# A change to a kernel

A Trainium2 kernel in Tile. Each change is traced through the code before it is run; then its result is given, and at the end why.

## The inputs

From the reference program:

~~~python
D_MODEL = 1024
BATCH = 1
SEQ = 1024
DEPTH = 2
N_MIXERS = 2
CONV_WIDTH = 3
HEAD_DIM = 64
N_Q_HEADS = D_MODEL // HEAD_DIM
N_KV_HEADS = 4
GROUP = N_Q_HEADS // N_KV_HEADS
WINDOW = 128
BLOCK = 128
D_FF = ((8 * D_MODEL // 3 + 255) // 256) * 256
QKV_WIDTH = (N_Q_HEADS + 2 * N_KV_HEADS) * HEAD_DIM
N_CONV_LAYERS = (DEPTH + 1) // 2
N_ATTN_LAYERS = DEPTH // 2
EPS = 1e-6
kernel_name = "hybrid_shortconv_swa_sink_alibi_swiglu"
_drawn_inputs = setup_inputs
def setup_inputs(seed: int = 0) -> dict:
    key = jax.random.key(seed)
    ks = jax.random.split(key, 14)
    f32 = jnp.float32
    d = D_MODEL
    def w(k, shape, fan_in):
        return jax.random.normal(k, shape, f32) * (fan_in ** -0.5)
    return {
        "x": jax.random.normal(ks[0], (BATCH, SEQ, d), f32),
        "conv_w_in": w(ks[1], (N_CONV_LAYERS, d, 3 * d), d),
        "conv_w": w(ks[2], (N_CONV_LAYERS, CONV_WIDTH, d), CONV_WIDTH),
        "conv_w_out": w(ks[3], (N_CONV_LAYERS, d, d), d),
        "attn_w_qkv": w(ks[4], (N_ATTN_LAYERS, d, QKV_WIDTH), d),
        "attn_q_gain": 1.0 + 0.05 * jax.random.normal(ks[5], (N_ATTN_LAYERS, HEAD_DIM), f32),
        "attn_k_gain": 1.0 + 0.05 * jax.random.normal(ks[6], (N_ATTN_LAYERS, HEAD_DIM), f32),
        "attn_sinks": 0.5 * jax.random.normal(ks[7], (N_ATTN_LAYERS, N_Q_HEADS), f32),
        "attn_w_o": w(ks[8], (N_ATTN_LAYERS, N_Q_HEADS * HEAD_DIM, d), N_Q_HEADS * HEAD_DIM),
        "norm_mixer": 1.0 + 0.05 * jax.random.normal(ks[9], (DEPTH, d), f32),
        "norm_ffn": 1.0 + 0.05 * jax.random.normal(ks[10], (DEPTH, d), f32),
        "ffn_w_gate_up": w(ks[11], (DEPTH, d, 2 * D_FF), d),
        "ffn_w_down": w(ks[12], (DEPTH, D_FF, d), D_FF),
    }
def setup_inputs(seed=0):
    import zlib
    import numpy as np
    out = dict(_drawn_inputs(seed))
    spreads = {}
    factors = {'attn_q_gain': 6.288, 'attn_k_gain': 6.275, 'attn_sinks': 200.0}
    for name, (base, spread) in spreads.items():
        noise = np.random.default_rng([zlib.crc32(name.encode()), seed]).standard_normal(out[name].shape)
        drawn = base * np.exp(spread * noise) if base else spread * noise
        out[name] = __import__('jax').numpy.asarray(drawn.astype(out[name].dtype))
    for name, factor in factors.items():
        out[name] = (out[name] * factor).astype(out[name].dtype)
    return out
~~~

## The kernel

This version passes the check below. Parts that the changes do not touch are left out, as marked.

~~~python
import heapq
from collections import deque
from contextlib import ExitStack
from types import SimpleNamespace
import concourse.bass as bass
import concourse.tile as tile
from concourse import mybir
from concourse._compat import with_exitstack
F32 = mybir.dt.float32
F32R = mybir.dt.float32r
AF = mybir.ActivationFunctionType
ALU = mybir.AluOpType
P = 128
# ... lines 14 to 17 left out
HD = 64
NH = 16
DFF = 2816
NF = DFF // P
# ... lines 22 to 48 left out
SUMS = {2: 3, 3: 0, 5: 2, 6: 1}
GROUP = 4
HALF = T // 2
RING = 8
PAIRS = NF // 2
SLOTS = (PAIRS + 1) // 2
MM = 0.2265
LEAD = 13.0
@with_exitstack
def trunk_kernel(ctx: ExitStack, tc: tile.TileContext, xT, small, w_in, w_out, w_qk, w_v, w_o, w_gu, w_dn, out):
# ... lines 59 to 63 left out
    def slot(tag, shape=(P, D), dtype=F32, bufs=1):
        uid[0] += 1
        return sb.tile(list(shape), dtype, tag=tag, name=f"{tag}_{uid[0]}", bufs=bufs)
# ... lines 67 to 71 left out
    def plain(ap):
        return ap.bitcast(F32)
    class Weights:
# ... lines 75 to 84 left out
        def load(self, src, k0, n):
            c = slice(k0 * P, (k0 + n) * P)
            nc.sync.dma_start(self.raw[:, c].rearrange("p (k c) -> p k c", c=P), src)
# ... lines 88 to 94 left out
        def split(self, k0, n, hi_eng, lo_eng):
            c = slice(k0 * P, (k0 + n) * P)
            if self.hi is None:
                self.alloc()
            if hi_eng is act:
                act.copy(self.hi[:, c], self.raw[:, c])
            else:
                hi_eng.tensor_copy(self.hi[:, c], self.raw[:, c])
            lo_eng.tensor_tensor(self.lo[:, c], self.raw[:, c], plain(self.hi)[:, c], ALU.subtract)
    def load_w(src, n, hi_eng=act, lo_eng=dve):
# ... lines 105 to 131 left out
        for _ in gen:
            pass
    def times(out_t, ps, in1):
        for src, c in ps.parts:
# ... lines 136 to 141 left out
        slot(tag, bufs=2)
# ... lines 143 to 146 left out
    X = [slot(f"X{k}") for k in range(NK)]
# ... lines 148 to 176 left out
        act.activation(y, t, AF.Exp, scale=-0.5)
# ... lines 178 to 198 left out
        one = slot("s0", (P, P), F32R)
# ... lines 200 to 217 left out
        for src, c in ps.parts:
# ... lines 219 to 227 left out
    def conv_layer():
# ... lines 229 to 244 left out
        for _ in range(WARM):
# ... lines 246 to 253 left out
        for k in range(NK):
# ... lines 255 to 260 left out
            if k < 2 or k % 2 == 0:
                n = 1 if k < 2 else 2
                for w in (wb, wx, wc):
                    w.split(k, n, act, dve)
            finish_x(0, k, k == 0, hi_eng=dve if k < 2 else act, ss_eng=dve, parts=2 if k == 0 else 1)
# ... lines 266 to 271 left out
        for k in range(0, NK, 2):
            wc1.split(k, 2, act, dve)
        line = Line()
        at = line.at
        line.end = -2 * 18 * MM
# ... lines 277 to 281 left out
        def mean():
# ... lines 283 to 287 left out
            dve.tensor_scalar(r["m"], ps[:, 0:NB], 1.0 / D, EPS, ALU.mult, ALU.add)
            rsqrt(r["r"], r["m"], (P, NB))
        def turn():
            for h in (0, 1):
                rows[h] = bank(("P2", "P3")[h])
# ... lines 293 to 298 stand in the diff
        units, bank_at, ring_granule = tools.units, tools.bank_at, tools.ring_granule
        B, put = operands_of(
            line,
            {
                0: ("A0", "A1"),
                1: ("A2", "A3"),
                2: ("XS2", "XS3"),
# ... lines 306 to 308 left out
                6: ("XS0", "XS1"),
# ... lines 310 to 312 left out
        halves = (lo_half, hi_half)
# ... lines 314 to 319 left out
        in_sums = [tc.dram_tile((4, P, 4 * P), F32, name=f"s0_{u}") for u in range(GROUP)]
        for u in range(GROUP):
            it = {}
            at(-30.0 + u, load_pair, it, f"A{2 + u}", *sources(u))
            at((-9.0, -5.5, 3.5, 6.0)[u], sums_in_place, it, 0, 4)
            at((-6.4, -2.9, 6.1, 8.6)[u], store_sums, it, in_sums[u])
        kept = {name: tc.dram_tile((P, T), F32, name=f"in_{name}") for name in ("b0", "x0", "c0", "c1")}
        def keep(name, ps, tag, t):
            it = {}
            def copy(i):
                if not it:
                    it["x"] = slot(tag)
                act.copy(it["x"][:, halves[i]], ps.half(i))
            at(t, copy, 0)
            at(t + 0.05, copy, 1)
            at(t + 1.3, lambda: nc.sync.dma_start(kept[name], it["x"]))
        def scale(h, m):
            c = halves[h]
            g = cst[:, C_GAIN + m : C_GAIN + m + 1]
            dve.scalar_tensor_tensor(X[m][:, c], X[m][:, c], g, rows[h], ALU.mult, ALU.mult)
        T2 = {}
# ... lines 341 to 344 left out
        def t2(p):
            def get():
                if p // 2 not in T2:
                    T2[p // 2] = slot("WL", (P, 2, HALF), bufs=2)
                return T2[p // 2][:, p % 2]
# ... lines 350 to 378 left out
        for _ in range(3 * NK):
# ... lines 380 to 383 left out
        def taps(j, h, u_of, t):
# ... lines 385 to 390 left out
            def add(s):
                a = max(c.start, s)
                y = Y[j][:, a : c.stop]
                dve.scalar_tensor_tensor(y, u_of()[:, a - s : c.stop - s], w[2 - s], y, ALU.mult, ALU.add)
# ... lines 395 to 400 left out
        def unit_product(u, k, tag, direct):
            kind, j = plan_[u]
            name = {0: "a", 1: "b1", 2: "a", 3: "a", 4: "a", 5: "b", 6: "b" if direct else "b6"}[k]
            get = bank_at(u, name, tag)
            start = k in (0, 1, 5) or k == 6 and not direct
            ops_of = lambda: B[k]
            w1, w2 = sources(u)
            if not direct:
                src = {0: w1[:, 0], 1: w1[:, 1], 4: w2[:, 1]}
                src = src[k] if k in src else in_sums[u][SUMS[k]]
# ... lines 411 to 419 left out
            def sa(i):
                return units[u, "sa"][:, halves[i]]
            def add(x):
                dve.tensor_tensor(x(), get(), x(), ALU.add)
            s3 = lambda: units[u, "s3"]
# ... lines 425 to 428 left out
                def f():
                    units[u, "sa"] = slot(sa_tags[u])
                    act.copy(sa(0), get())
# ... lines 432 to 442 left out
                def f():
                    units[u, "s3"] = slot(f"s{u % 2}", (P, HALF))
                    act.copy(s3(), get())
# ... lines 446 to 454 left out
                def f():
                    if u in (2, 3):
                        units[u, "s3"] = X[2 * u - 2 - 2 * (u == 2)][:, lo_half]
                    else:
                        units[u, "s3"] = slot(f"s{u % 2}", (P, HALF))
                    act.copy(s3(), get())
# ... lines 461 to 489 left out
        def unit_weights(u, t):
            it = {}
            srcs = sources(u)
# ... lines 493 to 498 left out
            def first():
                a, b = (slot("WL", (P, 2, 4 * P), bufs=2) for _ in range(2))
                units[u, "s", 2], units[u, "s", 3], units[u, "s", 5], units[u, "s", 6] = a[:, 0], a[:, 1], b[:, 0], b[:, 1]
                w1, w2 = units[u, "w1"], units[u, "w2"]
# ... lines 503 to 527 left out
        def back(name, tag, t):
            def load():
                R[name] = slot(tag)
                nc.sync.dma_start(R[name], kept[name])
            def mult(h):
# ... lines 533 to 549 left out
        def split_z(j, tag, h, t):
            it = {}
            def hi():
                if z[j] is None:
                    z[j] = pair_slot(tag)
                it["steps"] = split_steps(z[j][:, 0, halves[h]], z[j][:, 1, halves[h]], Y[j][:, halves[h]])
                it["steps"][0]()
            at(t, hi)
            at(t + 0.7, lambda: it["steps"][1]())
        def load_again(m, t):
            def load():
                X[m] = slot(f"X{m}")
                load_x(m)
            at(t, load)
        def lead_in(part):
# ... lines 565 to 572 left out
            tags = ("A0", "A1", "A2", "A3", "A4", "A5", "XS4", "XS5")
# ... lines 574 to 580 left out
                load_again(j, s + again[j])
            return {(0, 0): 4, (0, 1): 4}
        channel_mixer(
            0,
# ... lines 585 to 591 stand in the diff
            lead_in=lead_in,
            slots=(
                ("XS0", "XS1"),
                ("XS2", "XS3"),
                ("XS4", "XS5"),
                ("A0", "A1"),
                ("XS6", "XS7"),
                ("A2", "A3"),
                ("A4", "A5"),
# ... lines 601 to 608 stand in the diff
        def __init__(self):
            self.end = 0.0
            self.parts = []
            self.heap = []
            self.n = 0
        def at(self, t, f, *args):
            self.n += 1
            heapq.heappush(self.heap, (t, self.n, f, args))
        def work(self, n, f, *args):
            self.parts.append((self.end, f, args))
            self.end += n * MM
        def until(self, t):
            while self.heap and self.heap[0][0] <= t + 1e-6:
                _, _, f, args = heapq.heappop(self.heap)
                f(*args)
        def run(self):
            for t, f, args in self.parts:
# ... lines 626 to 628 left out
    def sums_of(a11, a12, a21, a22, s2, s3, s1, s4):
        return [
            lambda: dve.tensor_tensor(s3, a11, a21, ALU.subtract),
            lambda: dve.tensor_tensor(s2, a22, s3, ALU.subtract),
# ... lines 633 to 661 stand in the diff
            nc.sync.dma_start(it["raw"][:, i], w)
    def sums_in_place(it, i=0, n=2):
        raw = it["raw"]
        a11, a12, a21, a22 = raw[:, 0, 0], raw[:, 0, 1], raw[:, 1, 0], raw[:, 1, 1]
        for o, a, b, op in (
            (a11, a11, a21, ALU.subtract),
            (a21, a21, a22, ALU.add),
            (a22, a22, a11, ALU.subtract),
            (a12, a12, a22, ALU.subtract),
        )[i : i + n]:
            dve.tensor_tensor(o, a, b, op)
    def store_sums(it, dst):
        nc.gpsimd.dma_start(dst.rearrange("s p c -> p s c"), it["raw"].rearrange("p w e c -> p (w e) c"))
    def split_steps(out_hi, out_lo, raw, lo_eng=dve):
# ... lines 676 to 681 stand in the diff
        units = {}
        def rooms(tags):
            out_ = []
            for tag in tags:
                if tag in ("WH", "WL"):
                    out_.append(lambda tag=tag: (slot(tag, (P, 2, 4 * P), F32R, bufs=2), tag))
# ... lines 688 to 695 left out
        ring = deque(ring_tags)
# ... lines 697 to 700 left out
        def load_raw(it, src, n):
            raw = slot(("WR", "WH")[raws["n"] % 2], (P, 4 * P), bufs=2)[:, 0 : n * P]
            raws["n"] += 1
            nc.sync.dma_start(raw, src)
            it["raw"] = raw
        def split_granule(it, raw_of, n, room, t, lo_eng=dve):
            def hi():
# ... lines 708 to 710 left out
                it["steps"] = split_steps(w[:, 0, 0 : n * P], w[:, 1, 0 : n * P], raw, lo_eng)
                it["steps"][0]()
            at(t, hi)
            at(t + 0.8, lambda: it["steps"][1]())
        def granule_work(it, n, ops_of, j, bank_of, start, stop):
            for e in range(n):
                def three(e=e):
# ... lines 718 to 720 left out
                    c = slice(e * P, (e + 1) * P)
# ... lines 722 to 726 left out
        def ring_granule(n, ops_of, j, bank_of, start, stop, src=None, raw_of=None, room=None, split=True, lo_eng=dve):
            it = {}
            t = line.end
            if src is not None:
                at(t - LEAD - 7.0, load_raw, it, src, n)
                raw_of = lambda: it["raw"]
            if split:
                split_granule(it, raw_of, n, room or ring_room, t - LEAD, lo_eng)
            granule_work(it, n, ops_of, j, bank_of, start, stop)
            if split and room is None:
                at(line.end, lambda: ring.append(it["tag"]))
            return it
        def bank_at(u, name, tag):
            def get():
                if (u, name) not in units:
                    units[u, name] = bank(tag)
                return units[u, name]
            return get
# ... lines 745 to 750 left out
            split_granule=split_granule,
            granule_work=granule_work,
            ring_granule=ring_granule,
            bank_at=bank_at,
# ... lines 755 to 767 stand in the diff
        return B, put
    def channel_mixer(layer, next_stage, src_of, operands, raw_tags, extra_tags, keep_tags, slots, begin_with=(), first_w=None, line=None, lead_in=None):
        line = line or Line()
        at = line.at
# ... lines 772 to 774 left out
        tail = n_op * 3 * MM
        unit = 12 * MM
        tools = scheme(line, [f"G{(3 + i) % RING}" for i in range(RING)])
        units, rooms, ring, ring_room = tools.units, tools.rooms, tools.ring, tools.ring_room
# ... lines 779 to 781 left out
        def tail_weights(h, m, t):
            it = {}
            c = slice(0, n_op * P)
            if keep_tags is None:
                def load():
                    it["w"] = Weights()
                    it["w"].load(src_of(m), 0, n_op)
                def hi():
                    it["w"].alloc()
                    it["steps"] = split_steps(it["w"].hi[:, c], it["w"].lo[:, c], it["w"].raw[:, c])
                    it["steps"][0]()
                at(t - 14.0, load)
                at(t - 5.2, hi)
                at(t - 4.2, lambda: it["steps"][1]())
# ... lines 796 to 798 left out
            elif h == 0:
                def load():
                    raw = slot("WR", (P, n_op * P), bufs=2)
                    nc.sync.dma_start(raw.rearrange("p (k c) -> p k c", c=P), src_of(m))
                    it["raw"] = raw
                at(t - 9.0, load)
# ... lines 805 to 810 left out
        def tail_part(h, m, ks):
# ... lines 812 to 814 left out
            w, get = tails[h, m]
# ... lines 816 to 825 left out
        def tail_item(h, m, k0=0):
            c = slice(h * HALF, h * HALF + HALF)
            tail_part(h, m, range(k0, n_op))
            get = tails[h, m][1]
            t = line.end
            def square():
# ... lines 832 to 834 left out
                else:
                    units["sq", h, m] = slot(f"G{10 + m % 2}", (P, HALF))
                    act.activation(units["sq", h, m], X[m][:, c], AF.Square)
            at(t + 0.05, lambda: dve.tensor_tensor(X[m][:, c], get(), X[m][:, c], ALU.add))
            at(t + 0.8, square)
            at(t + 0.9, lambda: nc.gpsimd.dma_start(xres[m][:, c], X[m][:, c]))
            if m:
                at(t + 1.6, lambda: dve.tensor_tensor(state["ss", h], state["ss", h], units["sq", h, m], ALU.add))
        B, put = operands_of(line, slots)
        def half_chain(h, t):
# ... lines 845 to 850 left out
            def guess():
                v["m"] = slot("hr_m", (P, NB, 2), bufs=2)[:, 0:4, 0]
                v["r"] = slot("hr_t", (P, NB, 2), bufs=2)[:, 0:4, 0]
                dve.tensor_scalar(v["m"], v["ps"][:, 0:4], 1.0 / D, EPS, ALU.mult, ALU.add)
# ... lines 855 to 863 left out
        def scale(h, m):
            c = slice(h * HALF, h * HALF + HALF)
            g0 = C_GAIN + (1 if layer == 0 else 3) * NK
            g = cst[:, g0 + m : g0 + m + 1]
            dve.scalar_tensor_tensor(X[m][:, c], X[m][:, c], g, units["rows", h], ALU.mult, ALU.mult)
        first_items = {}
        if lead_in is not None:
            first_items = lead_in(tail_part)
        origin = line.end - sum(first_items.values()) * 3 * MM
        begin1 = origin + 8 * tail
        begin2 = origin + 16 * tail
        for h in (0, 1):
            for m in range(NK):
                tail_item(h, m, first_items.get((h, m), 0))
# ... lines 878 to 912 stand in the diff
        for odd in (0, 1):
            if odd and whole:
                t = begin1 + 28.0
            for p in range(4):
                at(t, scale, 0, 2 * p + odd)
                put(odd, p, lambda p=p, odd=odd: X[2 * p + odd][:, lo_half], t + 0.8)
# ... lines 919 to 921 left out
        T2 = {}
        def t_lo(p):
            return X[2 * p][:, lo_half], X[2 * p][:, hi_half], X[2 * p + 1][:, lo_half], X[2 * p + 1][:, hi_half]
        def sum_t1(p):
            b11, b12, b21, b22 = t_lo(p)
            dve.tensor_tensor(b11, b12, b11, ALU.subtract)
        def sum_t2(p):
# ... lines 929 to 941 stand in the diff
            at(t + 1.2, sum_t1, p)
            at(t + 1.8, sum_t2, p)
            put(2, p, lambda p=p: T2[p // 2][:, p % 2], t + 2.4)
            t += 3.2
        t = begin2 + 20.5
        for p in range(4):
            at(t, sum_t3, p)
            put(3, p, lambda p=p: X[2 * p][:, hi_half], t + 0.6)
            t += 2.2
        for p in range(4):
            put(5, p, lambda p=p: X[2 * p][:, lo_half], t - 0.8)
# ... lines 953 to 962 stand in the diff
            state["silu"] = act.activation(x, x, AF.Silu)
        def unit_product(u, k, tag, direct):
            name = {0: "a", 1: "b1", 2: "a", 3: "a", 4: "a", 5: "b", 6: "b"}[k]
            get = bank_at(u, name, tag)
            start = k in (0, 1, 5)
            ops_of = lambda: B[k]
            if u < GROUP:
                srcs = {0: w_gu[layer, u][:, 0], 1: w_gu[layer, u][:, 1], 4: w_gu[layer, NF + u][:, 1]}
                if k < 3:
                    it = early[k, u]
                    granule_work(it, 4, ops_of, 0, get, start, True)
# ... lines 974 to 980 stand in the diff
                    0: lambda: units[u, "w1"][:, 0],
                    1: lambda: units[u, "w1"][:, 1],
                    4: lambda: units[u, "w2"][:, 1],
                }
                ring_granule(4, ops_of, 0, get, start, True, raw_of=raw_of.get(k) or (lambda: units[u, "s", k]))
            t = line.end
            e = {}
            def sa(i):
                return units[u, "sa"][:, i]
            if k == 0:
                def f():
                    units[u, "sa"] = slot(f"G{8 + u % 4}", (P, 2, HALF))
                    act.copy(sa(0), get())
                at(t + 0.05, f)
            if k == 1:
                at(t + 0.05, lambda: dve.tensor_tensor(sa(0), get(), sa(0), ALU.add))
                at(t + (unit + 0.7 if direct else 0.8), lambda: silu(sa(0)))
# ... lines 998 to 1004 stand in the diff
                    units[u, "s3"] = slot(tag, (P, HALF))
                    act.copy(units[u, "s3"], get())
                at(t + 0.05, f)
                if direct:
                    at(t + 0.75, c22)
            if k == 5 and not direct:
                at(t + 0.05, c22)
# ... lines 1012 to 1024 stand in the diff
                    dst = hidden[layer][u // 4]
                    q = u // 2 % 2
                    tt = {}
                    def f():
# ... lines 1029 to 1038 stand in the diff
                        nc.gpsimd.dma_start(dst[4:6, q].rearrange("k p c -> p k c"), tt["b"])
                    at(t + 5.6, f)
                    at(t + 9.2, g)
                    at(t + 11.0, stores)
        def bank_tag(u, k):
            return "acc" if k in (0, 2, 3, 4) else f"P{u % 2}" if k == 1 or u < 2 else "acc"
        for k in (0, 1, 2, 3, 4, 5, 6):
            for u in range(GROUP):
                unit_product(u, k, bank_tag(u, k), False)
        def unit_weights(u, t):
            it = {}
            def load1():
                units[u, "w1"] = slot("WR", (P, 2, 4 * P), bufs=2)
                nc.sync.dma_start(units[u, "w1"], w_gu[layer, u])
            def load2():
                units[u, "w2"] = slot("WH", (P, 2, 4 * P), bufs=2)
                nc.sync.dma_start(units[u, "w2"], w_gu[layer, NF + u])
            def first():
# ... lines 1057 to 1063 stand in the diff
                at(t - 9.3 * unit, load2)
            else:
                at(t - 11.7 * unit, load1)
                at(t - 9.4 * unit, load2)
# ... lines 1068 to 1072 left out
        def next_operand(m, h, t):
            c = slice(h * HALF, h * HALF + HALF)
            def hi():
# ... lines 1076 to 1078 left out
                act.activation(xs[m][:, 0, c], X[m][:, c], AF.Copy, scale=g)
            def lo():
                g = cst[:, C_GAIN + next_stage * NK + m : C_GAIN + next_stage * NK + m + 1]
                dve.scalar_tensor_tensor(xs[m][:, 1, c], X[m][:, c], g, plain(xs[m][:, 0, c]), ALU.mult, ALU.subtract)
            at(t, hi)
            at(t + 0.9, lo)
        def down_product(u, k, granules):
            m1, m2 = 2 * u, 2 * u + 1
            srcs = {0: w_dn[layer, m1][:, 0], 1: w_dn[layer, m1][:, 1], 4: w_dn[layer, m2][:, 1]}
            src = srcs[k] if k in srcs else down_sums[layer][u][SUMS[k]]
            name = {1: "d1", 5: "e", 6: "e"}.get(k, "d")
            get = bank_at(u, name, bank_tag(u, k))
            for g in granules:
                n = min(4, PAIRS - 4 * g)
                c = slice(4 * g * P, (4 * g + n) * P)
                last = 4 * g + n == PAIRS
                ring_granule(n, lambda: HB[k], 4 * g, get, k in (0, 1, 5) and g == 0, last, src=src[:, c])
            if not last:
                return
# ... lines 1098 to 1104 stand in the diff
                at(t + 0.8, lambda: nc.sync.dma_start(out[m * P : (m + 1) * P, c], X[m][:, c]))
                return
            first = (k, u) in ((1, 0), (5, 0))
            def square():
                sq = slot(f"s{h}", (P, HALF)) if first else slot("WL", (P, HALF), bufs=2)
                act.activation(sq, X[m][:, c], AF.Square)
# ... lines 1111 to 1115 left out
            if not first:
                at(t + 1.6, lambda: dve.tensor_tensor(state["ss", h], state["ss", h], units["sq", k, u], ALU.add))
            if k == 6:
                next_operand(m, h, t + 0.85)
        steady = lambda u, k: unit_product(u, k, {1: "P1", 5: "P0", 6: "P0"}.get(k, "acc"), True)
        steady_begins = line.end
        steady(GROUP, 0)
        steady(GROUP, 1)
        begin = line.end + 7 * (NF - GROUP) * unit - 2 * unit
        for u in range(GROUP, NF):
            more = u + 1 < NF
# ... lines 1127 to 1133 left out
            steady(u, 4)
            if more:
                steady(u, 6)
                steady(u + 1, 1)
# ... lines 1138 to 1149 stand in the diff
        staging = deque(["G10", "G11"])
        at(begin - 5 * unit, staging.append, "G8")
        at(begin + 8.5, staging.append, "G9")
        def load_hidden(k, i, t, t_split):
            n = min(2, PAIRS - 2 * i)
            it = {}
            def load():
                it["tag"] = staging.popleft()
                it["raw"] = slot(it["tag"], (P, 2, HALF))[:, 0:n]
# ... lines 1159 to 1165 stand in the diff
                staging.append(it["tag"])
            at(t, load)
            at(t_split, hi)
            at(t_split + 1.2, lo)
        for i, d in enumerate((7.6, 7.0, 4.7, 4.2, 3.2, 1.6)):
            load_hidden(0, i, begin - d * unit, begin - (d - 2.2) * unit)
        for k in range(1, KINDS):
            s = begin + GROUP * down * k
            for i in range(SLOTS):
                load_hidden(k, i, s - 26.5 + 4.0 * i, s - 20.0 + 4.0 * i)
        def load_x(m):
            X[m] = slot(f"X{m}")
            nc.sync.dma_start(X[m], xres[m])
        for m, d in ((0, 1.0), (2, 1.5), (1, 2.0), (3, 2.5), (4, 17.0), (6, 20.0), (5, 22.0), (7, 22.5)):
            at(begin + d, load_x, m)
        for g in range(3):
            for u in range(0 if g else 2, GROUP):
                down_product(u, 0, [g])
        assert abs(line.end - begin - GROUP * down) < 1e-3
        for k in range(1, KINDS):
            if k == KINDS - 1 and next_stage is not None:
                t = line.end
                for i, (m, h) in enumerate([(m, 0) for m in range(NK)] + [(m, 1) for m in range(1, NK, 2)]):
# ... lines 1189 to 1200 stand in the diff
        if next_stage is not None:
            state["xs"] = xs
    def after_silu(op):
        issue_behind(op, state["silu"], "of use to the attention layer only")
    def attention_layer():
        xs = [state["xs"][k] for k in range(NK)]
        sinks = cst[:, C_SINK : C_SINK + NK]
        sinks_op = dve.tensor_scalar(sinks, sinks, -1.0, None, ALU.mult)
        qkg = cst[:, C_QG : C_QG + 1]
        qkg_op = dve.scalar_tensor_tensor(
            qkg, qkg, 1.0 / HD**0.5, cst[:, C_KG : C_KG + 1], ALU.mult, ALU.mult
# ... lines 1212 to 1218 left out
        def head_mean(st):
            m = slot("hr_m", (P, NB, 2), bufs=2)
            dve.scalar_tensor_tensor(
# ... lines 1222 to 1225 left out
                ALU.mult,
                ALU.add,
            )
            return m
        def head_log(m):
            y = slot("hr_y", (P, NB, 2), bufs=3)
            act.activation(y, m, AF.Ln)
            return y
        def head_guess(y, inv):
            act.activation(y, y, AF.Exp, scale=-0.5)
            t = slot("hr_t", (P, NB, 2), bufs=2)
            dve.tensor_tensor(t, y, y, ALU.mult)
            if inv is not None:
                dve.tensor_tensor(y, y, inv.unsqueeze(1).to_broadcast([P, NB, 2]), ALU.mult)
            return t
        def head_newton(y, t, m):
            dve.scalar_tensor_tensor(t, t, -0.5, m, ALU.mult, ALU.mult)
# ... lines 1243 to 1262 left out
        def keep_v(q, ps):
            for i in range(4):
                rb = r[:, 4 * q + i : 4 * q + i + 1]
                hi, lo = v[q][:, i, :, 0, :], v[q][:, i, :, 1, :]
                src = ps[i].rearrange("p (g d) -> p g d", d=HD)
# ... lines 1268 to 1279 left out
        def spread(eng, wide, y):
            copy = act.copy if eng is act else eng.tensor_copy
# ... lines 1282 to 1318 left out
        def keep_q(i, acc):
            t = {}
            def copy(h):
                if h == 0:
                    t["raw"] = slot("G7") if i + 1 < NK else t["both"][:, 0, :]
                src, c = acc.parts[h]
                act.copy(t["raw"][:, c], src)
# ... lines 1326 to 1350 left out
            def part_hi(h, e):
                rows, _ = halves(e)
# ... lines 1353 to 1399 left out
        def maxima(i, b):
# ... lines 1401 to 1405 left out
            for sub in (0, 1):
                _, n = sub_keys(b, sub)
# ... lines 1408 to 1476 left out
        def divide_steps(p, h, k):
# ... lines 1478 to 1493 left out
            def scale():
# ... lines 1495 to 1512 left out
        units = [(i, b) for i in range(NK) for b in range(NB)]
# ... lines 1514 to 1525 left out
        def step(work, full=True):
# ... lines 1527 to 1594 left out
        with tc.manual_schedule(engines={E.PE, E.Activation, E.DVE, E.Pool}):
# ... lines 1596 to 1627 left out
            free = ["XS3", "XS4"]
            first_w = {}
            for m in range(NK):
                acc = Acc()
                work = product(acc, w, o_split, len(early))
                for k in range(len(early)):
                    if m + 1 < NK and k == 0:
                        w_next = Weights()
                        w_next.load(w_o[m + 1][:, 0 : len(early), :], 0, len(early))
                    if todo and pos["n"] >= 2 * NB * (todo[0] // 2 + 1) + 8:
                        split_o(todo.pop(0), free.pop(0), 0)
                    if m == NK - 1 and k == 0:
                        for t, tag in ((NK - 2, "XS5"), (NK - 1, "XS7")):
                            o_split[t] = pair_slot(tag)
                            for i, f in enumerate(split_o_half(t, 0, dve)):
                                plan(0.5 + i, f)
                        for t, tag in enumerate(("WH", "WL")):
                            raw = slot("WR", (P, len(late) * P), bufs=2)
                            nc.sync.dma_start(raw.rearrange("p (k c) -> p k c", c=P), w_o[t][:, len(early) :, :])
                            first_w[t] = {"w": slot(tag, (P, 2, len(late) * P), F32R, bufs=2)}
                            for i, f in enumerate(split_steps(first_w[t]["w"][:, 0], first_w[t]["w"][:, 1], raw)):
                                plan(1 + t + 0.5 * i, f)
                    step(work, full=k != REST and pos["n"] < NU + 3)
                    if m + 1 < NK and k in (1, 2):
                        w_next.split(2 * (k - 1), 2, act, pool)
# ... lines 1653 to 1660 left out
        for e in (0, 1):
            wide, rows, scale = divisions[NK // 2 - 1, 1, e]
            hi, lo = split_o_half(NK - 2 + e, 1, dve)
            begin_with += [(0.0 + 2.7 * e, wide), (2.6 + 2.5 * e, rows), (2.6 + 2.5 * e, scale), (6.5 + 1.2 * e, hi), (7.5 + 1.2 * e, lo)]
        channel_mixer(
            1,
            None,
            lambda m: w_o[m][:, len(early) :, :],
# ... lines 1669 to 1675 stand in the diff
                ("XS0", "XS1"),
                ("XS2", "XS6"),
                ("XS3", "XS4"),
                ("XS5", "XS7"),
                ("A5", "A0"),
                ("A3", "A4"),
                ("A1", "A2"),
# ... lines 1683 to 1695 left out
def _small(inp):
# ... lines 1697 to 1702 left out
    for s, g in enumerate(gains):
# ... lines 1704 to 1735 left out
        "w_gu": np.stack([_pair_tiles(w) for w in inp["ffn_w_gate_up"]]),
        "w_dn": np.stack([_pair_tiles(w) for w in inp["ffn_w_down"]]),
    }
_NAMES = ["xT", "small", "w_in", "w_out", "w_qk", "w_v", "w_o", "w_gu", "w_dn"]
def kernel(**inputs):
# ... lines 1741 to 1749 left out
    args.append(nc.dram_tensor("out_0", (D, T), F32, kind="ExternalOutput").ap())
# ... lines 1751 to 1754 left out
~~~

## The check

Each version is built for the chip and then run in the instruction-level simulator with its race detector on. The run must end, and the outputs must be finite and agree with the reference within bounds. A version can fail by a data race, a semaphore race, a deadlock, NaN or inf, wrong values, a read of memory that it has not written, or a refusal by the build. The simulator fills memory that was never written with NaN and refuses most reads of bytes that still belong to an earlier tile. Tile gives a tile its slot at its first write; tiles of one tag take their slots in the order in which the code first writes them, while other ready work may be reordered; a deadlock over slots is found when the kernel is built.

## Change 1, to the kernel above

~~~diff
--- before.py
+++ after.py
@@ -293,6 +293,7 @@
                 for b in range(4):
                     row = r["r"][:, 4 * h + b : 4 * h + b + 1]
                     pe.transpose(rows[h][:, b * P : (b + 1) * P], row.to_broadcast([P, P]), ident)
+        first_added_sums(0, line, 60.0, 18.0)
         at(-7.6, mean)
         at(-5.0, turn)
         tools = scheme(line, ["G0", "G3", "G6", "G7", "G1", "G2", "G4", "G5"])
@@ -585,7 +586,7 @@
             2,
             lambda m: w_out[m],
             z,
-            raw_tags=("XS0", "XS1", "XS2", "XS3"),
+            raw_tags=("XS0", "XS2", "XS3"),
             extra_tags=("XS6", "XS7"),
             keep_tags=None,
             line=line,
@@ -601,8 +602,8 @@
             ),
         )
     xres = [tc.dram_tile((P, T), F32, name=f"xres{m}") for m in range(NK)]
-    first_sums = [[tc.dram_tile((4, P, 4 * P), F32, name=f"s1_{l}_{u}") for u in range(GROUP)] for l in range(2)]
-    down_sums = [[tc.dram_tile((4, P, PAIRS * P), F32, name=f"s2_{l}_{u}") for u in range(GROUP)] for l in range(2)]
+    first_sums = [tc.dram_tile((4, GROUP, P, 5 * P), F32, name=f"s1_{l}") for l in range(2)]
+    down_sums = [[tc.dram_tile((4, P, (PAIRS + 1) * P), F32, name=f"s2_{l}_{u}") for u in range(GROUP)] for l in range(2)]
     hidden = [[tc.dram_tile((KINDS, 2, P, HALF), F32, name=f"h_{l}_{i}") for i in range(SLOTS)] for l in range(2)]
     lo_half, hi_half = slice(0, HALF), slice(HALF, T)
     class Line:
@@ -633,29 +634,28 @@
             lambda: dve.tensor_tensor(s4, a12, s2, ALU.subtract),
             lambda: dve.tensor_tensor(s1, a21, a22, ALU.add),
         ]
-    def weight_sums(dst, w1, w2, j0, n, raw_tag, sum_tag, line=None, t=0.0):
-        c = slice(j0 * P, (j0 + n) * P)
-        it = {}
-        def load():
-            raw = slot(raw_tag, (P, 2, 2, 2 * P), bufs=2 if raw_tag == "WL" else 1)[:, :, :, 0 : n * P]
-            nc.sync.dma_start(raw[:, 0], w1[:, :, c])
-            nc.sync.dma_start(raw[:, 1], w2[:, :, c])
-            it["raw"] = raw
-        def add():
-            raw = it["raw"]
-            s = it["s"] = slot(sum_tag, (P, 4, 2 * P), bufs=2 if sum_tag == "WL" else 1)[:, :, 0 : n * P]
-            for f in sums_of(raw[:, 0, 0], raw[:, 0, 1], raw[:, 1, 0], raw[:, 1, 1], s[:, 3], s[:, 0], s[:, 2], s[:, 1]):
-                f()
-        def store():
-            nc.gpsimd.dma_start(dst[:, :, c].rearrange("s p c -> p s c"), it["s"])
-        if line is None:
-            load()
-            add()
-            store()
-        else:
-            line.at(t, load)
-            line.at(t + 7.0, add)
-            line.at(t + 9.5, store)
+    def pure_sums_of(a11, a12, a21, a22, s2, s3, s1, s4):
+        return [
+            lambda: dve.tensor_tensor(s3, a11, a21, ALU.add),
+            lambda: dve.tensor_tensor(s2, a22, s3, ALU.add),
+            lambda: dve.tensor_tensor(s4, a12, s2, ALU.add),
+            lambda: dve.tensor_tensor(s1, a21, a22, ALU.add),
+        ]
+    def added_sums(dst, parts, line, t, gap):
+        def copy(i):
+            nc.sync.dma_start(dst[i], parts[i])
+        def add(to, of):
+            nc.gpsimd.dma_start(dst[to], dst[of], accum_op=ALU.add)
+        for i in range(4):
+            line.at(t + 0.5 * gap * i, copy, i)
+        for i, (to, of) in enumerate(((0, 2), (2, 3), (3, 0), (1, 3))):
+            line.at(t + gap * (2.5 + i), add, to, of)
+    def first_added_sums(layer, line, t, gap):
+        tile_ = first_sums[layer]
+        for u in (0, 2):
+            dst = [tile_[i, u : u + 2][:, :, 0 : 4 * P] for i in range(4)]
+            parts = [w_gu[layer, r * NF + u : r * NF + u + 2][:, :, c] for r, c in ((0, 0), (0, 1), (1, 0), (1, 1))]
+            added_sums(dst, parts, line, t + 0.5 * u * gap, gap)
     def load_pair(it, tag, w1, w2):
         it["raw"] = slot(tag, (P, 2, 2, 4 * P))
         for i, w in enumerate((w1, w2)):
@@ -676,6 +676,11 @@
         return (
             lambda: act.copy(out_hi, raw),
             lambda: lo_eng.tensor_tensor(out_lo, raw, plain(out_hi), ALU.subtract),
+        )
+    def split_steps_of_minus(out_hi, out_lo, raw, lo_eng=dve):
+        return (
+            lambda: act.activation(out_hi, raw, AF.Copy, scale=-1.0),
+            lambda: lo_eng.scalar_tensor_tensor(out_lo, raw, -1.0, plain(out_hi), ALU.mult, ALU.subtract),
         )
     def scheme(line, ring_tags):
         at = line.at
@@ -755,13 +760,14 @@
         )
     def operands_of(line, slots):
         B = {k: [] for k in range(KINDS)}
-        def put(k, p, src, t, lo_eng=dve):
+        def put(k, p, src, t, lo_eng=dve, minus=False):
             it = {}
+            split = split_steps_of_minus if minus else split_steps
             def hi():
                 if not B[k]:
                     B[k] = [slot(tag, (P, 2, 2, HALF), F32R) for tag in slots[k]]
                 o = B[k][p // 2][:, p % 2]
-                it["steps"] = split_steps(o[:, 0, :], o[:, 1, :], src(), lo_eng)
+                it["steps"] = split(o[:, 0, :], o[:, 1, :], src(), lo_eng)
                 it["steps"][0]()
             line.at(t, hi)
             line.at(t + 0.9, lambda: it["steps"][1]())
@@ -878,35 +884,31 @@
         early = {(k, u): {} for k in range(3) for u in range(GROUP)}
         extra_rooms = rooms(extra_tags)
         pairs = [{} for u in range(GROUP)]
-        whole = len(raw_tags) == GROUP
+        whole = layer == 0
         def first_raw(u, k):
             if k < 2:
                 return pairs[u]["raw"][:, 0, k]
-            return pairs[u]["raw"][:, 1, 1] if whole else pairs[0]["s2"][:, u]
+            return pairs[0]["s2"][:, u]
         def load_first(u):
             if u % 2 == 0:
                 pairs[u]["both"] = slot(raw_tags[u // 2], (P, 2, 2, 4 * P))
             pairs[u]["raw"] = pairs[u - u % 2]["both"][:, u % 2 : u % 2 + 1]
             nc.sync.dma_start(pairs[u]["raw"][:, 0], w_gu[layer, u])
         def load_s2():
-            pairs[0]["s2"] = slot(raw_tags[0], (P, 4, 4 * P))
+            pairs[0]["s2"] = slot(raw_tags[2], (P, 4, 4 * P))
             for u in range(GROUP):
-                nc.sync.dma_start(pairs[0]["s2"][:, u], first_sums[layer][u][SUMS[2]])
+                nc.sync.dma_start(pairs[0]["s2"][:, u], first_sums[layer][SUMS[2], u][:, 0 : 4 * P])
         for u in range(GROUP):
             if whole:
                 t = (origin + 4.0, origin + 12.0, begin1 + 1.0, begin1 + 8.0)[u]
-                at(t, load_pair, pairs[u], raw_tags[u], w_gu[layer, u], w_gu[layer, NF + u])
-                ts = (t + 8.0, t + 10.0, t + 18.0)
-                at(t + 12.0, sums_in_place, pairs[u], 0)
-                at(t + 14.0, sums_in_place, pairs[u], 2)
-                at(t + 15.5, store_sums, pairs[u], first_sums[layer][u])
+                at(t, load_first, u)
+                ts = (t + 8.0, t + 10.0, (begin1 + 9.0 + 2.0 * u))
             else:
                 at(origin + 1.0 + u, load_first, u)
                 ts = [origin + 8 * tail * f for f in (0.28 + 0.14 * u, 0.35 + 0.14 * u, 0.9 + 0.07 * u)]
             for k in range(3):
                 split_granule(early[k, u], lambda u=u, k=k: first_raw(u, k), 4, extra_rooms[u] if k == 2 else ring_room, ts[k])
-        if not whole:
-            at(origin + 8 * tail * 0.65, load_s2)
+        at(begin1 if whole else origin + 8 * tail * 0.65, load_s2)
         half_chain(0, begin1)
         pace = 1.2 if tail > 3.5 else 1.1
         t = begin1 + 6.2
@@ -929,13 +931,13 @@
             if p % 2 == 0:
                 T2[p // 2] = slot("WL", (P, 2, HALF), bufs=2)
             b11, b12, b21, b22 = t_lo(p)
-            dve.tensor_tensor(T2[p // 2][:, p % 2], b22, b11, ALU.subtract)
+            dve.tensor_tensor(T2[p // 2][:, p % 2], b11, b22, ALU.subtract)
         def sum_t3(p):
             b11, b12, b21, b22 = t_lo(p)
             dve.tensor_tensor(b12, b22, b12, ALU.subtract)
         def sum_t4(p):
             b11, b12, b21, b22 = t_lo(p)
-            dve.tensor_tensor(b21, b21, T2[p // 2][:, p % 2], ALU.subtract)
+            dve.tensor_tensor(b21, b21, T2[p // 2][:, p % 2], ALU.add)
         for p in range(4):
             at(t, scale, 1, 2 * p)
             at(t + 0.6, scale, 1, 2 * p + 1)
@@ -953,10 +955,10 @@
             t += 0.9
         for p in range(4):
             at(t, sum_t4, p)
-            put(4, p, lambda p=p: X[2 * p + 1][:, lo_half], t + 0.6)
+            put(4, p, lambda p=p: X[2 * p + 1][:, lo_half], t + 0.6, minus=True)
             t += 2.0
         for p in range(4):
-            put(6, p, lambda p=p: X[2 * p + 1][:, hi_half], t - 0.8)
+            put(6, p, lambda p=p: X[2 * p + 1][:, hi_half], t - 0.8, minus=True)
             t += 1.0
         H = {}
         def silu(x):
@@ -974,7 +976,7 @@
                     if k < 2:
                         at(line.end, lambda: ring.append(it["tag"]))
                 else:
-                    src = srcs[k] if k in srcs else first_sums[layer][u][SUMS[k]]
+                    src = srcs[k] if k in srcs else first_sums[layer][SUMS[k], u][:, 0 : 4 * P]
                     ring_granule(4, ops_of, 0, get, start, True, src=src)
             else:
                 raw_of = {
@@ -998,7 +1000,7 @@
             if k == 2:
                 at(t + 0.05, lambda: act.copy(sa(1), get()))
             def c22():
-                dve.tensor_tensor(units[u, "s3"], units[u, "b"], units[u, "s3"], ALU.add)
+                dve.tensor_tensor(units[u, "s3"], units[u, "b"], units[u, "s3"], ALU.subtract)
             if k == 3:
                 def f():
                     tag = f"s{u % 2}" if u not in (2, 3) else "X0" if u == 2 else "X2"
@@ -1012,13 +1014,13 @@
             if k == 4:
                 def f():
                     H[u] = slot(("X4", "X6", "X1", "X3")[u % 4])
-                    dve.tensor_tensor(H[u][:, lo_half], get(), sa(0), ALU.mult)
+                    dve.scalar_tensor_tensor(H[u][:, lo_half], get(), -1.0, sa(0), ALU.mult, ALU.mult)
                 def g():
                     nc.gpsimd.dma_start(hidden[layer][u // 4][u % 2, u // 2 % 2], H[u][:, lo_half])
                 at(t + 0.05, f)
                 at(t + 0.8, g)
             if k == 6:
-                at(t + 0.05, lambda: dve.tensor_tensor(sa(1), get(), sa(1), ALU.add))
+                at(t + 0.05, lambda: dve.tensor_tensor(sa(1), sa(1), get(), ALU.subtract))
                 at(t + 0.8, lambda: silu(sa(1)))
                 at(t + 1.6, lambda: dve.tensor_tensor(H[u][:, hi_half], units[u, "s3"], sa(1), ALU.mult))
                 if u % 2:
@@ -1029,10 +1031,10 @@
                         tt["a"], tt["b"] = slot("X5", (P, 2, HALF)), slot("X7", (P, 2, HALF))
                         he = H[u - 1]
                         dve.tensor_tensor(tt["b"][:, 1], he[:, hi_half], he[:, lo_half], ALU.subtract)
-                        dve.tensor_tensor(tt["a"][:, 0], H[u][:, hi_half], tt["b"][:, 1], ALU.subtract)
+                        dve.tensor_tensor(tt["a"][:, 0], tt["b"][:, 1], H[u][:, hi_half], ALU.subtract)
                     def g():
                         dve.tensor_tensor(tt["a"][:, 1], H[u][:, hi_half], H[u - 1][:, hi_half], ALU.subtract)
-                        dve.tensor_tensor(tt["b"][:, 0], H[u][:, lo_half], tt["a"][:, 0], ALU.subtract)
+                        dve.tensor_tensor(tt["b"][:, 0], H[u][:, lo_half], tt["a"][:, 0], ALU.add)
                     def stores():
                         nc.gpsimd.dma_start(dst[6, q], H[u][:, hi_half])
                         nc.gpsimd.dma_start(dst[2:4, q].rearrange("k p c -> p k c"), tt["a"])
@@ -1057,7 +1059,7 @@
                 a, b = (slot("WL", (P, 2, 4 * P), bufs=2) for _ in range(2))
                 units[u, "s", 2], units[u, "s", 3], units[u, "s", 5], units[u, "s", 6] = a[:, 0], a[:, 1], b[:, 0], b[:, 1]
                 w1, w2 = units[u, "w1"], units[u, "w2"]
-                it["f"] = sums_of(w1[:, 0], w1[:, 1], w2[:, 0], w2[:, 1], a[:, 0], a[:, 1], b[:, 0], b[:, 1])
+                it["f"] = pure_sums_of(w1[:, 0], w1[:, 1], w2[:, 0], w2[:, 1], a[:, 0], a[:, 1], b[:, 0], b[:, 1])
                 it["f"][0]()
             if u == GROUP:
                 at(t - 9.7 * unit, load1)
@@ -1098,7 +1100,8 @@
             t = line.end
             m, h = {0: (m1, 0), 1: (m1, 0), 2: (m1, 1), 3: (m2, 1), 4: (m2, 0), 5: (m2, 1), 6: (m1, 1)}[k]
             c = slice(h * HALF, h * HALF + HALF)
-            at(t + 0.05, lambda: dve.tensor_tensor(X[m][:, c], get(), X[m][:, c], ALU.add))
+            op = ALU.subtract if k in (3, 4, 6) else ALU.add
+            at(t + 0.05, lambda: dve.tensor_tensor(X[m][:, c], X[m][:, c], get(), op))
             if k in (0, 2, 3):
                 return
             if next_stage is None:
@@ -1138,12 +1141,12 @@
             else:
                 down_product(1, 0, [0])
                 steady(u, 6)
-        pieces = [(m, j, min(2, PAIRS - j)) for j in range(0, PAIRS, 2) for m in range(GROUP)]
-        step = (begin - 14.0 - steady_begins - 12.0) / len(pieces)
-        for i, (m, j, n) in enumerate(pieces):
-            weight_sums(
-                down_sums[layer][m], w_dn[layer, 2 * m], w_dn[layer, 2 * m + 1], j, n, "X0", "X2", line, steady_begins + 12.0 + step * i
-            )
+        for m in range(GROUP):
+            dst = [down_sums[layer][m][i][:, 0 : PAIRS * P] for i in range(4)]
+            parts = [w_dn[layer, 2 * m + r][:, c] for r in (0, 1) for c in (0, 1)]
+            added_sums(dst, parts, line, steady_begins + 75.0 * m, 9.0)
+        if layer == 0:
+            first_added_sums(1, line, begin + 10.0, 18.0)
         order = ((0, 1, 2), (5, 3, 4), (6, 0, 1), (2, 4, 5), (3, 6, 0), (1, 2, 4), (5, 3, 6))
         slots2 = [[tag for k in ks for tag in slots[k]] for ks in order]
         down = 3 * PAIRS * MM
@@ -1159,7 +1162,8 @@
                 nc.sync.dma_start(it["raw"], hidden[layer][i][k, 0:n].rearrange("j p c -> p j c"))
             def hi():
                 o = HB[k][i] = slot(slots2[k][i], (P, 2, 2, HALF), F32R)
-                it["steps"] = split_steps(o[:, 0:n, 0, :], o[:, 0:n, 1, :], it["raw"])
+                split = split_steps_of_minus if k in (4, 6) else split_steps
+                it["steps"] = split(o[:, 0:n, 0, :], o[:, 0:n, 1, :], it["raw"])
                 it["steps"][0]()
             def lo():
                 it["steps"][1]()
@@ -1189,12 +1193,6 @@
                     next_operand(m, h, t + 0.5 + 2.0 * i)
             for u in range(GROUP):
                 down_product(u, k, [0, 1, 2])
-        if layer == 0:
-            for i in range(2 * GROUP):
-                u = i // 2
-                weight_sums(
-                    first_sums[1][u], w_gu[1, u], w_gu[1, NF + u], 2 * (i % 2), 2, "WL", "WL", line, begin + 20.0 + 12.0 * i
-                )
         E = mybir.EngineType
         with tc.manual_schedule(engines={E.PE, E.Activation, E.DVE, E.Pool, E.SP}):
             line.run()
@@ -1669,7 +1667,7 @@
             [o_split[i] for i in late],
             begin_with=begin_with,
             first_w=first_w,
-            raw_tags=("A1", "A0"),
+            raw_tags=("A1", "A0", "A1"),
             extra_tags=("A5", "A0"),
             keep_tags=("WH", "WL", "A2", "A3", "A4"),
             slots=(
~~~

### Trace

1. The hunks in order.
 - `conv_layer` adds `first_added_sums(0, line, 60.0, 18.0)`.
 - Layer 0 raw tags drop to `XS0, XS2, XS3`.
 - `first_sums[l]` becomes one DRAM tile (4, 4, 128, 640). Each `down_sums` tile gains a pad block, giving width 1536.
 - `weight_sums` goes. In its place come `pure_sums_of`, `added_sums` (sync copies plus gpsimd accumulating DMAs) and `first_added_sums`.
 - `split_steps_of_minus` and `put(..., minus=)` are new.
 - `whole` becomes `layer == 0`, and both layers use `load_first` and `load_s2`.
 - The signs of T2, T4, C22, H and sa(1) change, and so do the hidden operands and the updates of X.
 - Scheduling of the down sums and the layer 1 sums changes. Layer 1 raw tags become `A1, A0, A1`.

2. Contents of the sums. `parts` run (0,0), (0,1), (1,0), (1,1), so dst[0..3] = a11, a12, a21, a22. The adds run in this order:
 - dst0 += dst2 gives a11+a21.
 - dst2 += dst3 gives a21+a22.
 - dst3 += dst0 gives a11+a21+a22.
 - dst1 += dst3 gives a12 plus that.
 `SUMS = {2: 3, 3: 0, 5: 2, 6: 1}` then reads s2 = dst3, s3 = dst0, s1 = dst2, s4 = dst1. `pure_sums_of` forms the same four, and its call fills `a[:,0], a[:,1], b[:,0], b[:,1]` for keys 2, 3, 5, 6.

3. Does the algebra still close in the gate/up products? Let T1 = b12-b11, T2 = b22-T1, T3 = b22-b12, T4 = T2-b21.
 - The stored T2 is b11-b22 with b11 already T1, so it is -T2. Bank "a" after k=0 and k=2 is a11·b11 - s2·T2.
 - k=3 adds s3·T3.
 - The k=4 store is b21 + (-T2) = -T4, and `minus=True` makes it T4, so a22·T4 is added.
 - Expanding by b: T2 = b22-b12+b11 and T4 = b22-b12+b11-b21. The b11 terms are a11 - (a11+a21+a22) + a22 = -a21. The b12 terms are s2 - s3 - a22 = 0. The b22 terms are -s2+s3+a22 = 0. The b21 term is -a22. Bank "a" is therefore -C21, and `-1.0` in the product with sa(0) restores it.

4. C12 is `sa(1) - get()`, with sa(1) = a11·b11 - s2·T2 and b = s1·T1 - s4·b22 (k=6 has `minus=True`).
 - b11: a11 - s2 + s1 = 0.
 - b12: s2 - s1 = a11.
 - b22: -s2 + s4 = a12.
 That is C12. C22 is `b - s3` = s1·T1 - a11·b11 + s2·T2 - s3·T3.
 - b11: -s1-a11+s2 = 0.
 - b12: s1-s2+s3 = a21.
 - b22: s2-s3 = a22.
 This is right too. Both subtractions have one PSUM input, which the Trainium skill's PSUM page allows for VectorE. H's `scalar_tensor_tensor` likewise has only `get()` in PSUM.

5. Down products. `tt["b"][:,1]` = T1. `tt["a"][:,0]` = T1 - ho.hi = -T2. `tt["a"][:,1]` = T3. `tt["b"][:,0]` = ho.lo - T2 = -T4. Stores go a to kinds 2, 3 and b to kinds 4, 5. `load_hidden` negates kinds 4 and 6. Bank d is then +C12's part at k=2 (ADD), -U3 at k=3 (subtract, m2 half 1) and -C21 at k=4 (subtract). Bank e is P5 at k=5 (ADD), and P5 - s4·b22 at k=6 (subtract). `ALU.subtract if k in (3, 4, 6)` matches every case. Each `down_product` call has its own `op` for its lambda.

6. The negated split. hi = Copy(-x) into F32R; lo = (x·-1) - hi. The order of `ALU.mult, ALU.subtract` gives -x - hi, so hi+lo = -x. `next_operand` already shows the same two instruction forms, and both operands here lie in SBUF. The conv calls of `put` keep `minus=False`, and `sums_of` is still defined for them.

7. Shapes of the DMAs. `tile_[i, u:u+2][:, :, 0:512]` is (2,128,512). The source `w_gu[layer, r*22+u : +2][:, :, c]` has the same shape. Down: `[:, 0:1408]` against `w_dn[...][:, c]`, (128,1408). Reads use `[SUMS[k], u][:, 0:512]` and down columns below 1408, so the pad is never read. The accumulate is issued from gpsimd, which the Trainium skill's DMA page requires, and no cast occurs. Rows of 512 and 1408 elements are below the 2048 element CCE maximum. The two-row outer dim makes the sync copy run on at most 2 engines. That is slow, but it means 128 runs per engine, far below 65,535.

8. Can two accumulates race? The DMA page warns that an accumulate reads, then writes, and that one queue gives no order. Add 2 writes dst2, which add 1 reads. Add 3 writes dst3, which add 2 reads, and reads dst0, which add 1 writes. Add 4 reads dst3. Each is a RAW, WAR or WAW pair on one DRAM tile inside Tile's tracking, and Tile emits the completion waits. The copy before each accumulate is a WAW pair on the same bytes. The groups u=0 and u=2 touch disjoint rows. No element is named twice by one DMA.

9. Is every sum traced before its first reader?
 - Layer 0: group u=0 has copies at 60, 69, 78, 87 and adds at 105, 123, 141, 159. Group u=2 starts at 78 and its last add is at 177. The reader `load_s2` is at `begin1`, after the conv products. Most of the conv projection's 3072 output columns go through 10 paired units of 7 products at 2.718, about 190, which precede it, plus 8·5.4 of tail. The exact start lies in omitted lines, but the margin is large.
 - Down: m=3 ends at steady_begins + 225 + 49.5 = 274.5. `begin` is about steady_begins + 342, and the first sum load (k=2) is near begin + 60 - 20.
 - Layer 1: the last add is at begin + 10 + 18 + 99 = begin + 127. The down phase is 7·4·7.48 = 209 long, and the reader is behind the attention layer.

10. Slots of layer 0. XS0 holds units 0 and 1 (loads at origin+4 and +12, splits at +12, +14, +20, +22). B[0] takes XS0 after begin1+6.2, with begin1 = origin+43. XS2 holds units 2 and 3, whose last split is at begin1+18. XS3 holds s2, loaded at begin1 and split at begin1+9, 11, 13, 15. B[1] takes XS2 and XS3 at begin1+28.8, after all those reads. `(P,4,4P)` is 8192 bytes, equal to `(P,2,2,HALF)`. `load_first(3)` uses `pairs[2]["both"]`, set by u=2 seven units earlier. The ring order of the eight k<2 granules is unchanged. The extra rooms are used in order 0, 1, 2, 3. Layer 1 puts s2 in A1, as before (`raw_tags[2]` is now A1), at fraction 0.65, after the unit 0 and 1 splits end at 0.49.

11. Could the queues cycle? For its data, a Pool add waits only on sync copies and earlier adds. A copy reads an external input and writes a fresh DRAM tile, so it waits on no slot. Later Pool stores and SP loads may be late, yet every wait points back in the traced order, so no cycle forms. The removed X0, X2 and WL staging took its own loads and stores with it, and no visible reader of it remains.

12. Weighing. Signs, indices, slots and readers all close. The riskiest access is `nc.gpsimd.dma_start(dst[to], dst[of], accum_op=ALU.add)` inside one DRAM tile, closed by Tile's RAW/WAR/WAW tracking and by copies placed at least a full gap earlier. What is left is whether the builder or race detector objects to DRAM-to-DRAM accumulation, on which the Trainium skill states no bar. The forecast is a pass.

Verdict before the run: it passes the check (chance of passing: 80 in 100).

### Result

The version passed the check. It also gave the right result on a Trainium2 chip.

## Why change 1 passed

A near version was refused by the build:

~~~text
ValueError: This dma_start needs 65 read and 33 write descriptors per DMA engine (16 in use): one per contiguous run of the last dimension (two reads per run, because it accumulates), plus one for the semaphore. On the nc.gpsimd queue each engine's descriptor ring holds 63 (dynamic_dma_scratch_size / 16 - 1). Split it into several dma_starts, or make the runs longer. Too many descriptors (out, then in_) for APs s1_0_112 and s1_0_112 with shapes [512, 512] and [512, 512]; aps [[640, 512], [1, 512]] and [[640, 512], [1, 512]]
  Generated at kernel.py:648
  line 1748, in kernel: with tile.TileContext(nc) as tc:
~~~

From that version to this one:

~~~diff
--- before.py
+++ after.py
@@ -653,7 +653,8 @@
     def first_added_sums(layer, line, t, gap):
         tile_ = first_sums[layer]
-        dst = [tile_[i][:, :, 0 : 4 * P] for i in range(4)]
-        parts = [w_gu[layer, r * NF : r * NF + GROUP][:, :, c] for r, c in ((0, 0), (0, 1), (1, 0), (1, 1))]
-        added_sums(dst, parts, line, t, gap)
+        for u in (0, 2):
+            dst = [tile_[i, u : u + 2][:, :, 0 : 4 * P] for i in range(4)]
+            parts = [w_gu[layer, r * NF + u : r * NF + u + 2][:, :, c] for r, c in ((0, 0), (0, 1), (1, 0), (1, 1))]
+            added_sums(dst, parts, line, t + 0.5 * u * gap, gap)
     def load_pair(it, tag, w1, w2):
         it["raw"] = slot(tag, (P, 2, 2, 4 * P))
~~~

The place that could most easily have broken is the Pool accumulate, `nc.gpsimd.dma_start(dst[to], dst[of], accum_op=ALU.add)`. The near version's message gives the rule: one descriptor per contiguous run of the last dimension, two reads per run when accumulating, plus one for the semaphore, and at most 63 per engine.

The near version added `tile_[i][:, :, 0 : 4 * P]` whole. That is 4·128 = 512 runs over 16 engines, or 32 each: 2·32+1 = 65 reads and 33 writes. 65 exceeds 63, so the build refused it.

Here `for u in (0, 2):` with `tile_[i, u : u + 2]` gives 256 runs, 16 per engine: 33 reads and 17 writes by the same rule, assuming the two-row slice folds over 16 engines as the four-row one did. The down sums have 128 rows of 1408 elements. If each row is one run, that is 17 reads and 9 writes.

The contents hold as well. The order `((0, 2), (2, 3), (3, 0), (1, 3))` leaves the pure sums where `SUMS` reads them. The two row groups are disjoint, the dependent adds go through DRAM tiles that Tile tracks, and the sign changes restore every product.

The trace in hindsight. The sign and index work of steps 2 to 5 recounts correctly and decided that the values hold. The trace never tested the limit that refused the near version.

Step 7 is likely false in "at most 2 engines" and "128 runs per engine". The message shows the four-row view folded to `[[640, 512], [1, 512]]` with 16 engines in use, so the two-row view likely folds to 256 rows, 16 per engine. Step 7 compared only with 65,535, the limit for the SP and Activation queues. The Pool ring's limit is 63 in this kernel.

Step 12's "states no bar" holds for DRAM-to-DRAM accumulation as such, but the skill's debugging page does warn of too many descriptors on the Pool queue, which step 12 did not weigh. The pass settles the doubt about DRAM-to-DRAM accumulation.

Step 9's start of layer 0's reader rested on left-out lines.

To carry over. When a change adds accumulating DMAs on the gpsimd queue, count two reads per contiguous run plus one for the semaphore, per engine after dimensions fold, and compare with what the ring holds (`dynamic_dma_scratch_size / 16 - 1`, 63 in this kernel) as well as checking order and values.
